# A change to a kernel

A Trainium2 kernel in Tile. Each change is traced through the code before it is run; then its result is given, and at the end why.

## The inputs

From the reference program:

~~~python
D_MODEL = 1024
BATCH = 1
SEQ = 1024
DEPTH = 1
GRID_W = 64
CTX_LEN = 256
CHUNK = 128
Q_BLOCK = 128
EPS = 1e-6
ROPE_THETA = 10000.0
N_MOD = 6
A_HEADS = 4
A_HEAD_DIM = 64
A_WIDTH = A_HEADS * A_HEAD_DIM
ATT_Q_HEADS = 8
ATT_KV_HEADS = 2
ATT_HEAD_DIM = 64
ATT_REP = ATT_Q_HEADS // ATT_KV_HEADS
ATT_WIDTH = ATT_Q_HEADS * ATT_HEAD_DIM
ATT_KV_WIDTH = ATT_KV_HEADS * ATT_HEAD_DIM
ATT_SCALE = ATT_HEAD_DIM ** -0.5
ROPE_AXIS_DIM = ATT_HEAD_DIM // 2
ROPE_AXIS_FREQS = ROPE_AXIS_DIM // 2
C_WIDTH = 256
D_MIX = A_WIDTH + ATT_WIDTH + C_WIDTH
D_FF = 2816
OFF_AU = 0
OFF_AV = OFF_AU + A_WIDTH
OFF_Q = OFF_AV + A_WIDTH
OFF_K = OFF_Q + ATT_WIDTH
OFF_V = OFF_K + ATT_KV_WIDTH
OFF_CB = OFF_V + ATT_KV_WIDTH
OFF_CC = OFF_CB + C_WIDTH
OFF_CH = OFF_CC + C_WIDTH
D_IN = OFF_CH + C_WIDTH
kernel_name = "hybrid_parallel_heads_diffusion_trunk"
_first_inputs = setup_inputs
~~~

## The kernel

This version passes the check below. Parts that the changes do not touch are left out, as marked.

~~~python
from contextlib import ExitStack
import concourse.bass as bass
import concourse.tile as tile
from concourse import mybir
from concourse.masks import make_identity
from concourse._compat import with_exitstack
F32 = mybir.dt.float32
F32R = mybir.dt.float32r
AF = mybir.ActivationFunctionType
ALU = mybir.AluOpType
AX = mybir.AxisListType
PSUM = bass.MemoryType.PSUM
P = 128
D = 1024
NT = 1024
NC_ = 256
NB8 = 18
NT2 = 11
NW4 = 6
AHEAD = 3
LATE = 6
KB = 8
DFF = 2816
NF = DFF // P
QD = 1
NQ = 1
PST = 3
GB0 = 10.3
AC0 = 11.3
WO0 = (11.5, 13, 15, 15.1)
X0 = ("c0 a0 b0 p0 e0 z0 a1 b1 p1 e1 z1", "c1 a2 b2 p2 e2 z2 a3 b3 p3 e3 z3", "")
PROG = "c0 T8+2 A5+2 a0 T9+2 b0 A6+2 A7+2 p0 e0 T0+1 A8+2 A9+2 F0+2 a1 T1+1 b1 p1 e1 T2+1 c1 T3+1 z0 A0+1 a2 b2 p2 a3 A1+1 z1 e2 T4+1 T5+1 A2+1 A3+1 z2 b3 T6+1 p3 e3 A4+1 z3 T7+1"
AVO = sorted((i + 1000 * int(t[3:]), int(t[1])) for i, t in enumerate(PROG.split()) if t[0] == "A")
AVF, AVL = AVO[0][1], AVO[-1][1]
CX = 1
NA = ("SS", "VV", "SS", "VV")
NBS = "SSSS"
NBC = "VVVV"
NCS = "SS"
NCC = "VV"
LXB = 6
# ... lines 42 to 44 left out
NPOS = 4
WKV = 3
DORD = ("m0", "x0", "x1", "s", "m1", "m2", "m3", "m4", "w", "m5")
ORD = ("SV", "", "")
GF = (0, 1)
QT = 3
NAV = 4
NAU = 4
FILL = 3
OFILL = 3
MLAG = 8
WOT = (0, 1, 2, 3)
OF0 = 3
PH = 4
EPS = 1e-6
@with_exitstack
def trunk(
    ctx: ExitStack,
    tc: tile.TileContext,
    x, c, cx, c_ctx, w_mod, b_mod, norm1_g, w_in, q_norm_g, k_norm_g,
    gmlp_w, gmlp_b, conv_c_w, w_out, norm2_g, ffn_up, ffn_conv_w, ffn_down,
    final_g, cos_t, sin_t, out,
):
    nc = tc.nc
    pinned = set()
    class Engine:
        def __init__(self, name, eng):
            self.name, self.eng = name, eng
        def __getattr__(self, op):
            fn = getattr(self.eng, op)
            def call(*a, **k):
                i = fn(*a, **k)
                return tc.keep_in_program_order(i) if self.name in pinned else i
            return call
    def order(names):
        pinned.clear()
        pinned.update(names)
    V, S = Engine("V", nc.vector), Engine("S", nc.scalar)
    G, T = Engine("G", nc.gpsimd), Engine("T", nc.tensor)
    def dma(o, i):
        return tc.keep_in_program_order(nc.sync.dma_start(o, i))
    def f(ap):
        return ap.bitcast(F32)
    def sub_lo(lo, src, hi):
        V.tensor_tensor(lo, src, f(hi), ALU.subtract)
    def pool(name, side=None):
        return tc.tile_pool(name=name, bufs=1, side=side, reuse_waits="tile")
    psb = {}
    def b1(name, n=512):
        pl, tag, bufs = psb["b1"]
        return pl.tile([P, n], F32, name=name, tag=tag, bufs=bufs)
    def b2(name):
        return psb["b2"].tile([P, 1024], F32, name=name, tag="b2", bufs=2)
    psp_ctx = ExitStack()
    psb["b1"] = (psp_ctx.enter_context(tc.tile_pool(name="psp", bufs=1, space=PSUM)), "b1", 8)
    const = ctx.enter_context(tc.tile_pool(name="const", bufs=1))
    wrp = ctx.enter_context(tc.tile_pool(name="wrp", bufs=1))
    big = ctx.enter_context(tc.tile_pool(name="big", bufs=1))
    def raw(name):
        return wrp.tile([P, 1024], F32, name=name, tag="wr", bufs=4)
    def b8(name, shape, dt=F32R):
        return big.tile(shape, dt, name=name, tag="b8", bufs=NB8)
    ident = const.tile([P, P], F32, name="ident")
    make_identity(nc, ident)
    sm = [const.tile([P, 32], F32, name=f"sm{i}") for i in range(4)]
    mhalf = const.tile([P, 16], F32, name="mhalf")
    G.memset(mhalf, -0.5)
    def rstd_gen(ss, n, width, pl, name, eng=V):
        v = pl.tile([P, width], F32, name=f"v_{name}", tag="rs_v", bufs=4)
        y = pl.tile([P, width], F32, name=f"y_{name}", tag="rs_y", bufs=4)
        t = pl.tile([P, width], F32, name=f"t_{name}", tag="rs_t", bufs=4)
        r = pl.tile([P, width], F32, name=f"r_{name}", tag="rs_r", bufs=4)
        eng.tensor_scalar(v, ss, 1.0 / n, EPS, ALU.mult, ALU.add)
        G.tensor_tensor(y, v, mhalf[:, 0:width], ALU.pow)
        yield r
        eng.tensor_tensor(t, v, y, ALU.mult)
        eng.tensor_tensor(t, t, y, ALU.mult)
        eng.tensor_scalar(t, t, -0.5, 1.5, ALU.mult, ALU.add)
        eng.tensor_tensor(r, y, t, ALU.mult)
    def rstd_from(*a):
        g = rstd_gen(*a)
        r = next(g)
        next(g, None)
        return r
    vrc = raw("vrc")[:, 0:P]
    vr = raw("vr")[:, 0:P]
    dma(vrc[0:8, :], c)
    dma(vrc[8:16, :], c_ctx)
    rows = {"c": 0, "cc": 8}
    at = 16
    small = []
    for nm, ap, n in (
        ("bm", b_mod, 48), ("n1", norm1_g, 8),
        ("n2", norm2_g, 8), ("cw", conv_c_w, 6), ("gb", gmlp_b, 4),
    ):
        small.append((vr[at - 16:at - 16 + n, :], ap))
        rows[nm] = at
        at += n
    NV = at
    vT = const.tile([P, NV], F32, name="vT")
# ... lines 145 to 147 left out
    def vec(nm, i):
        return vT[:, rows[nm] + i:rows[nm] + i + 1]
    sc_e = const.tile([P, 16], F32, name="sc_e")
    scT = const.tile([P, 8, 2], F32, name="scT")
# ... lines 152 to 158 left out
    modA = const.tile([P, KB, 2], F32, name="modA")
    modB = const.tile([P, KB, 2], F32, name="modB")
    mod2 = const.tile([P, 3, KB], F32, name="mod2")
    A2 = const.tile([P, KB], F32, name="A2")
    ones = const.tile([P, 2], F32, name="ones")
    V.memset(ones, 1.0)
    PASS = ((0, 0), (0, 1), (1, 0))
    def split3(hi, lo, src):
        S.copy(hi, src)
        sub_lo(lo, src, hi)
    kvq = ctx.enter_context(tc.tile_pool(name="kvq", bufs=1))
    KC = kvq.tile([P, 2, 2, NC_], F32R, name="KC", tag="kc", bufs=1)
    VC = kvq.tile([P, 2, 2, P], F32R, name="VC")
    bm1 = const.tile([P, KB], F32, name="bm1")
    def vecs2():
        pv = b1("pv2")
        T.transpose(pv[:, 0:NV - 16], vr[0:NV - 16, :], ident[0:NV - 16, 0:NV - 16])
        V.tensor_copy(vT[:, 16:NV], pv[:, 0:NV - 16])
        bm = rows["bm"]
        V.tensor_scalar(bm1, vT[:, bm + 8:bm + 16], 1.0, None, ALU.add)
    sel = const.tile([4, 2], F32, name="sel")
# ... lines 180 to 214 left out
    mlast = []
    def mod_run(js, acc, lag):
        n, at = 0, []
        for j in js:
            for half in range(2):
                for _ in mod_tail(j, half, acc(f"mac{j}{half}")):
                    n += 1
                    yield
                    if at and n >= at[0] + lag:
                        at.pop(0)
                        mlast.pop(0)()
                at.append(n)
        while mlast:
            n += 1
            yield
            if n >= at[0] + lag:
                at.pop(0)
                mlast.pop(0)()
    def fill(n):
        for _ in range(n):
            next(mfill, None)
# ... lines 236 to 238 left out
    def scores(tb, g):
        hf, i = tb // 4, tb % 4
# ... lines 241 to 243 left out
        def ctx_mm(pr):
            sc = box["sc"] = tps["pst"].tile([P, 2, NC_], F32, name=f"sc{tb}{g}{pr}", tag="sc",
                                      bufs=1)
            for j in range(2):
                lq = Qt[hf][g][:, 2 * pr + j, i * P:(i + 1) * P]
                for l in range(2):
                    T.matmul(sc[:, j, :], lq, KC[:, g, l, :], start=l == 0, stop=l == 1)
            V.tensor_reduce(st[:, 4 + 2 * pr:6 + 2 * pr], sc, axis=AX.X, op=ALU.max,
                            negate=True)
        def lat_mm(h, n):
            if n == 0:
                box["sl"] = tps["pst"].tile([P, NT], F32, name=f"sl{tb}{g}{h}", tag="sl", bufs=2)
            sl = box["sl"]
            lq = Qt[hf][g][:, h, i * P:(i + 1) * P]
            for l in range(2):
                T.matmul(sl[:, n * 512:(n + 1) * 512], lq,
                         Kt[g][:, l, n * 512:(n + 1) * 512], start=l == 0, stop=l == 1)
        def v(n, h):
            return st[:, 4 * n + h:4 * n + h + 1]
        def top(h):
            V.tensor_reduce(v(0, h), box["sl"], axis=AX.X, op=ALU.max, negate=True)
            V.tensor_tensor(v(2, h), v(0, h), v(1, h), ALU.min)
            box["sl", h] = box["sl"]
        def soft(h):
            if h == 0:
                if (tb, g) == (0, 0):
                    box["pc"] = raw("pc00").rearrange("p (h n) -> p h n", h=4)
                else:
                    box["pc"] = tps["tp"].tile([P, 4, NC_], F32, name=f"pc{tb}{g}", tag="pc",
# ... lines 273 to 281 left out
        def norm(h):
            V.tensor_tensor(v(5, h), v(3, h), v(4, h), ALU.add)
            V.reciprocal(v(6, h), v(5, h))
            for t_ in (box["pc"][:, h, :], pl[h + 1]):
                G.tensor_scalar(t_, t_, v(6, h), 1.0, ALU.mult, ALU.mult)
        ops = {"c": ctx_mm, "a": lambda h: lat_mm(h, 0), "b": lambda h: lat_mm(h, 1),
               "p": top, "e": soft, "z": norm}
        def item(t):
            for o in t.split():
                ops[o[0]](int(o[1]))
        return item, pl
    h_ctx = ExitStack()
    hp = h_ctx.enter_context(tc.tile_pool(name="hp", bufs=1))
    def pp_tile(name, h):
        if h:
            return b8(name, [P, 2, NT], F32)
        return hp.tile([P, 2, NT], F32, name=name, tag="h0", bufs=2)
    with ExitStack() as p_ctx:
        wk = p_ctx.enter_context(tc.tile_pool(name="wk", bufs=1))
        def ws(name):
            return wk.tile([P, 2, 256], F32R, name=name, tag="ws", bufs=12)
        def w1k(name, n=256, dt=F32, tag="w1k", bufs=6):
            return wk.tile([P, n], dt, name=name, tag=tag, bufs=bufs)
        ss1 = wk.tile([P, 10], F32, name="ss1")
        def load_x(name, src, i):
            t_ = b8(f"{name}{i}", [P, 2, 1024], F32)
            for j in range(2):
                r0 = (2 * i + j) * P
                dma(t_[:, j, :], src[r0:r0 + P, :])
            return [t_[:, j, :] for j in range(2)]
        def norm_x(*a):
            for _ in norm_gen(*a):
                pass
        def norm_gen(tiles, at, nm, sq, sc):
            n = len(tiles)
            jnk = {e: wk.tile([P, 1024], mybir.dt.bfloat16, name=f"jnk{nm}{e}", tag="ws", bufs=12)
# ... lines 318 to 323 left out
                    V.scalar_tensor_tensor(jnk["V"], t_, 1.0, t_, ALU.mult, ALU.mult,
                                           accum_out=acc)
# ... lines 326 to 334 left out
                    (V if sc[i] == "V" else G).tensor_scalar(t_, t_, r[:, i:i + 1], 1.0, ALU.mult,
                                                             ALU.mult)
        hT = [[hp.tile([P, 4, 512], F32R, name=f"hT0_{i}", tag="h0", bufs=2) if i < 2 else
               b8(f"hT0_{i}", [P, 4, 512]) for i in range(4)],
              [None] * 4]
        def hsl(half, kb, lo):
            return hT[half][2 * lo + kb // 4][:, kb % 4, :]
        tmph = {}
        def x_tr(nm, tiles, kb):
            pt = b1(f"pt{nm}{kb}")
            for i, t_ in enumerate(tiles):
                T.transpose(pt[:, i * P:(i + 1) * P], t_[:, kb * P:(kb + 1) * P], ident)
            return pt
# ... lines 348 to 360 left out
        def w_load(col):
            rs = []
            for hf in range(2):
                r = raw(f"wi{col}_{hf}").rearrange("p (k n) -> p k n", k=4)
                dma(r, w_in[hf * 512:(hf + 1) * 512, col:col + 256]
                    .rearrange("(k p) n -> p k n", p=P))
                rs.append(r)
            return rs
        def w_group(col, rs=None):
            res, rs = [], rs or w_load(col)
            def part(q):
                hi, lo = ws(f"wih{col}_{q}"), ws(f"wil{col}_{q}")
                src = rs[q // 2][:, 2 * (q % 2):2 * (q % 2) + 2, :]
                S.copy(hi, src)
                sub_lo(lo, src, hi)
                res.append((hi, lo))
            def rest():
                part(2)
                part(3)
# ... lines 380 to 382 left out
        c4 = wk.tile([P, KB, 4], F32R, name="c4")
# ... lines 384 to 386 left out
        def gemv_load(kb):
            wt = b8(f"wm_{kb}", [P, 2, KB, P], F32)
            for j in range(2):
                w_ = wt[:, j]
                dma(w_, w_mod[:, j * D + kb * P:j * D + (kb + 1) * P]
                    .rearrange("(k p) n -> p k n", p=P))
            wraw[kb] = wt
        whl = {}
        def gsplit(kb, j):
            if kb >= KB or kb in GF:
                return
            if j == 0:
                whl[kb] = [b8(f"wm{l}_{kb}", [P, KB, 2 * P]) for l in range(2)]
            hl = whl[kb]
            split3(hl[0][:, :, j * P:(j + 1) * P], hl[1][:, :, j * P:(j + 1) * P],
                   wraw[kb][:, j])
# ... lines 403 to 417 left out
        def mod_kb(kb, pm):
            n, sl = (2, ident[0:2, 0:2]) if kb in GF else (4, sel)
            ms = w1k(f"ms{kb}")[0:n, :]
            S.copy(ms, pm[0:n, 0:256])
            for j in range(2):
                T.matmul(pm[:, 256 + 2 * j:258 + 2 * j], ms[:, j * P:(j + 1) * P], sl,
                         start=True, stop=True)
            V.tensor_scalar(modB[:, kb, :], pm[:, 256:258], vec("bm", kb), None, ALU.add)
            V.tensor_scalar(modA[:, kb, :], pm[:, 258:260], bm1[:, kb:kb + 1], vec("n1", kb),
                            ALU.add, ALU.mult)
        def lhs_tok(tb):
            return lambda kb, l: hsl(tb // 4, kb, l)[:, (tb % 4) * P:(tb % 4 + 1) * P]
        def k_mm(pt, lhs, w, kb):
            for a, b in PASS:
                T.matmul(pt, lhs(kb, a), w(kb, b),
                         start=kb == 0 and a == b, stop=kb == KB - 1 and a == 1)
        def tok_mm(pt, lhs, w):
            for kb in range(KB):
                k_mm(pt, lhs, w, kb)
# ... lines 437 to 450 left out
        def hx(kb):
            px = x_tr("a", xt[0], kb)
            h_evac("a", px, 512, kb, 0, hsl(0, kb, 0), hsl(0, kb, 1), HI0[kb])
        def kk(kb):
            for tb in range(4):
                k_mm(pts[tb], lhs_tok(tb), w_kv, kb)
        def load_b():
            if len(xt) == 1:
                xt.append(load_x("xb", x[512:1024, :], 0) + load_x("xb", x[512:1024, :], 1))
        bgen = []
        def norm_b(t=None):
            if not bgen:
                bgen.extend(norm_gen(xt[1][i:i + 2], 4 + i, f"b{i}", NBS[i:i + 2], NBC[i:i + 2])
                            for i in (0, 2))
            for i in range(2):
                if t is None:
                    for _ in bgen[i]:
                        pass
# ... lines 469 to 516 left out
        def rope_tables():
            for i in range(2):
                G.tensor_tensor(rt[:, i, 0], csn[:, 0],
                                gqk[:, i, :].unsqueeze(1).broadcast_to([P, 8, 64]), ALU.mult)
                for a in range(2):
                    def hv(ap):
                        return ap.rearrange("p b (x s e) -> p b x s e", x=2, s=2)[:, :, :, a, :]
                    gs = gqk[:, i, :].rearrange("p (x s e) -> p x s e", x=2, s=2)[:, :, 1 - a, :]
                    G.tensor_tensor(hv(rt[:, i, 1]), hv(csn[:, 1]),
                                    gs.unsqueeze(1).broadcast_to([P, 8, 2, 16]), ALU.mult)
        def head_pre(src_ps, nh, nm):
            n = nh * 64
            q0 = w1k(f"q0_{nm}", tag="kd", bufs=5)[:, 0:n]
            sq = w1k(f"sq_{nm}")[:, 0:n]
            S.copy(q0, src_ps)
            S.activation(sq, src_ps, AF.Square)
            return q0, sq
        def head_rope(q0, sq, nh, gi, nm, tb):
            ssq = wk.tile([P, nh], F32, name=f"ssq_{nm}", tag="ssq", bufs=6)
# ... lines 536 to 557 left out
        def dup(ap):
            return ap.unsqueeze(2).broadcast_to([P, 2, 2, 64])
        pend = []
        def flush(keep):
            while len(pend) > keep:
                pend.pop(0)()
        def kv_pre(pt, nm, vdst):
            pre = head_pre(pt[:, 0:128], 2, f"k{nm}")
            v3 = pt[:, 128:256].rearrange("p (g d) -> p g d", g=2)
            split3(vdst[:, :, 0:64], vdst[:, :, 64:128], v3)
            return pre
# ... lines 569 to 575 left out
            def tail():
                pk = b1(f"pk{nm}")
                for g in range(2):
                    T.transpose(pk[:, g * P:(g + 1) * P], kd[:, g * P:(g + 1) * P], ident)
                for g in range(2):
                    hi, lo = kdst(g)
                    split3(hi, lo, pk[:, g * P:(g + 1) * P])
            pend.append(tail)
        def k_lat(tb):
            return lambda g: (Kt[g][:, 0, tb * P:(tb + 1) * P], Kt[g][:, 1, tb * P:(tb + 1) * P])
        def k_ctx(tb):
            return lambda g: (KC[:, g, 0, tb * P:(tb + 1) * P], KC[:, g, 1, tb * P:(tb + 1) * P])
        Vt = b8("V", [P, 8, 2, P])
        chains = []
        for tb in range(4):
# ... lines 591 to 596 left out
        def c_x(kb):
            if not hC:
                Kt[:] = [b8(f"K{g}", [P, 2, 1024]) for g in range(2)]
                hC.extend(b8(f"hC{i}", [P, KB, NC_]) for i in range(2))
            px = x_tr("c", xc, kb)
            h_evac("c", px, NC_, kb, 1, hC[0][:, kb, :], hC[1][:, kb, :], HI2[kb])
        for kb in range(KB + 2):
# ... lines 604 to 614 left out
        for kb in range(CX, 2):
            c_x(kb)
        kv_post(*chains.pop(0))
        for tb in range(4, 8):
# ... lines 619 to 622 left out
        for kb in range(2, KB + 2):
# ... lines 624 to 633 left out
        for tb in range(2):
            pre = kv_pre(pts[tb], f"c{tb}", VC[:, tb])
            chains.append((pre, f"c{tb}", None, k_ctx(tb)))
        def d_part(pt, w, j, hf, kbs):
            for kb in kbs:
                for a, b in PASS:
                    T.matmul(pt, w(kb, a)[:, j * P:(j + 1) * P], hsl(hf, kb, b),
                             start=kb == 0 and a == b, stop=kb == KB - 1 and a == 1)
        order("")
        macc = b8("macc", [P, 4, 512], F32)
        mfill = mod_run((0,), lambda nm: macc[:, int(nm[-1]), :], 2)
        QUAD = [(j, hf) for j in range(2) for hf in range(2)]
        def d_run(nm, w):
            pts = [b1(f"p{nm}{j}{hf}") for j, hf in QUAD[:2]]
            for kbs in (range(4), range(4, KB)):
                for pt, (j, hf) in zip(pts, QUAD):
                    d_part(pt, w, j, hf, kbs)
                    if kbs[0]:
                        yield pt
            for j, hf in QUAD[2:]:
                pt = b1(f"p{nm}{j}{hf}")
                d_part(pt, w, j, hf, range(KB))
                yield pt
        def t_run(nm, w, n):
            pts = [b1(f"p{nm}{tb}", 256) for tb in range(n)]
            for kbs in (range(4), range(4, KB)):
                for tb in range(n):
                    for kb in kbs:
                        k_mm(pts[tb], lhs_tok(tb), w, kb)
                    if kbs[0]:
                        yield pts[tb]
            for tb in range(n, 8):
                pt = b1(f"p{nm}{tb}", 256)
                tok_mm(pt, lhs_tok(tb), w)
                yield pt
        ch = b8("ch", [P, 2, 1024], F32)
        w_q = [None, None]
        for i, ((j, hf), pt) in enumerate(zip(QUAD, d_run("ch", w_ch))):
# ... lines 672 to 690 left out
                def q_mid(hg=hg, q3=q3, rb=rb):
                    next(hg, None)
                    V.tensor_tensor(q3, q3, rb, ALU.mult)
# ... lines 694 to 699 left out
                def q_tail(q3=q3, tb=tb, dst=Qt[hf][g][:, :, i * P:(i + 1) * P]):
                    pq = b1(f"pqt{g}{tb}")
                    for h in range(4):
                        T.transpose(pq[0:64, h * P:(h + 1) * P], q3[:, h, :], ident)
                    pq3 = pq[0:64].rearrange("p (h t) -> p h t", h=4)
                    S.copy(dst[0:64], pq3)
                    sub_lo(dst[64:128], pq3, dst[0:64])
# ... lines 707 to 715 left out
        for i, ((j, hf), pt) in enumerate(zip(QUAD, d_run("cc", w_cc))):
# ... lines 717 to 736 left out
        def ln(tb, pt):
# ... lines 738 to 740 left out
            mu = wk.tile([P, 4], F32, name=f"mu{tb}", tag="ssq", bufs=6)
# ... lines 742 to 747 left out
            var = wk.tile([P, 4], F32, name=f"var{tb}", tag="ssq", bufs=6)
# ... lines 749 to 755 left out
        for tb, pt in enumerate(t_run("av", w_av, NAV)):
# ... lines 757 to 772 left out
        for tb, pt in enumerate(t_run("au", w_au, NAU)):
# ... lines 774 to 794 left out
        def a_tr(j, hf):
            pt = b1(f"pa{j}{hf}")
            for i in range(4):
                T.transpose(pt[:, i * P:(i + 1) * P], u[:, hf * 4 + i, j * P:(j + 1) * P], ident)
            S.copy(aT[:, j, hf * 512:(hf + 1) * 512], pt)
        for j, hf in QUAD:
            a_tr(j, hf)
        QUAD[1:3] = QUAD[2:0:-1]
        for i, ((j, hf), pt) in enumerate(zip(QUAD, d_run("cb", w_cb))):
            sl = cmT[:, j, hf * 512:(hf + 1) * 512]
            V.tensor_tensor(sl, sl, pt, ALU.mult)
            if i == 1:
# ... lines 807 to 809 left out
                pst = tps["pst"] = ps_ctx.enter_context(
                    tc.tile_pool(name="pst", bufs=1, space=PSUM, reuse_waits="tile"))
# ... lines 812 to 815 left out
    gbp = ctx.enter_context(tc.tile_pool(name="gbp", bufs=1, side="right", reuse_waits="tile"))
    gB = [gbp.tile([P, 1024], F32, name="gB0", tag="gB0", bufs=1), None]
    def make_gB0():
        for half in range(2):
            pb = b1(f"pgb0{half}")
            for q in range(4):
                col = mod2[:, 0, 4 * half + q:4 * half + q + 1]
                T.matmul(pb[:, q * P:(q + 1) * P], col.broadcast_to([P, P]), ident,
                         start=True, stop=True)
            S.copy(gB[0][:, half * 512:(half + 1) * 512], pb)
    acm = [None, None]
    def make_acm(hf, tiles):
        for i, src in ((0, aT), (2, cmT)):
            split3(tiles[0][:, i:i + 2, :], tiles[1][:, i:i + 2, :],
                   src[:, :, hf * 512:(hf + 1) * 512])
        acm[hf] = tiles
    wos = []
    def w_out_part(i):
        n2, q = i // 4, i % 4
        r = raw(f"wo{i}").rearrange("p (k n) -> p k n", k=2)
        dma(r, w_out[q * 256:(q + 1) * 256, n2 * 512:(n2 + 1) * 512]
            .rearrange("(k p) n -> p k n", p=P))
        for kk in range(2):
            G.tensor_tensor(r[:, kk, :], r[:, kk, :], gB[0][:, n2 * 512:(n2 + 1) * 512], ALU.mult)
        t_ = b8(f"wos{i}", [P, 2, 2, 512])
        split3(t_[:, 0], t_[:, 1], r)
        wos.append(t_)
    with t_ctx:
# ... lines 844 to 846 left out
        EV = [(GB0, make_gB0),
              (AC0, lambda: make_acm(0, [b8(f"acm0{l}", [P, 4, 512]) for l in range(2)]))]
        EV += [(w, lambda: w_out_part(len(wos))) for w in WO0]
        def av(tb, g, pl):
            hf, i = tb // 4, tb % 4
            box = {}
            def tr_step(kb):
                tr = pst.tile([P, 512], F32, name=f"tr{tb}{g}{kb}", tag="tr", bufs=2)
                for h in range(4):
                    src = pl[0][:, h, kb * P:(kb + 1) * P] if kb < 2 else \
                        pl[h + 1][:, (kb - 2) * P:(kb - 1) * P]
                    T.transpose(tr[:, h * P:(h + 1) * P], src, ident)
                ph = tp.tile([P, 512], F32R, name=f"ph{tb}{g}{kb}", tag="ph", bufs=PH)
                pw = tp.tile([P, 512], F32R, name=f"pw{tb}{g}{kb}", tag="pw", bufs=PH)
                split3(ph, pw, tr)
                box[kb] = (ph, pw)
            def av_step(kb):
                if kb == AVF:
                    box["acc"] = pst.tile([P, 512], F32, name=f"acc{tb}{g}", tag="acc", bufs=1)
                acc = box["acc"]
                ph, pw = box.pop(kb)
                vv = VC[:, kb, g, :] if kb < 2 else Vt[:, kb - 2, g, :]
                T.matmul(acc, vv, ph, start=kb == AVF, stop=False)
                T.matmul(acc, vv, pw, start=False, stop=kb == AVL)
            def fin(_):
                acc = box["acc"]
                sh = tp.tile([64, 512], F32, name=f"sh{tb}{g}", tag="sh", bufs=1)
                S.copy(sh, acc[64:128, :])
                af = tp.tile([P, 2, P], F32, name=f"af{tb}{g}", tag="af", bufs=1)
                a4 = acc[0:64, :].rearrange("p (i e t) -> p i e t", i=2, e=2)
# ... lines 877 to 881 left out
                G.tensor_scalar(hi, af, 1.0, 1.0, ALU.mult, ALU.mult)
                G.tensor_tensor(lo, af, f(hi), ALU.subtract)
            return tr_step, av_step, fin
        xs, vs = {}, {0: av(0, 0, pl0)}
        prog = PROG.split()
        for n in range(len(prog), 20 * len(prog)):
            u_, at = n // len(prog), n % len(prog)
            if at == 0 and u_ < 16:
                xs[u_], pl = scores(u_ // 2, u_ % 2)
                vs[u_] = av(u_ // 2, u_ % 2, pl)
            t = prog[at]
            if t[0] in "TAF":
                k, d = t[1:].split("+")
                if 0 <= u_ - int(d) < 16:
                    vs[u_ - int(d)]["TAF".index(t[0])](int(k))
            elif u_ < 16:
                xs[u_](t)
            for e, f_ in EV:
                if n == int(e * len(prog)):
                    f_()
    def psum_main():
        ps_ctx.close()
        psm = ctx.enter_context(tc.tile_pool(name="psm", bufs=1, space=PSUM, reuse_waits="tile"))
        psb["b1"] = (psm, "b1", 8)
    drp = ctx.enter_context(tc.tile_pool(name="drp", bufs=1, space=bass.MemoryType.DRAM))
    xf = ctx.enter_context(pool("xf", "right"))
    fx = ctx.enter_context(pool("fx"))
    ss2 = xf.tile([P, 8], F32, name="ss2")
    fcw = xf.tile([P, 132], F32, name="fcw")
    def t2(name, shape=(P, 512), dt=F32):
        return fx.tile(list(shape), dt, name=name, tag="t2", bufs=NT2)
    def w4(name, shape, dt=F32R):
        return fx.tile(shape, dt, name=name, tag="w4", bufs=NW4)
    x1t = [None] * 4
    def x1(tb):
        return x1t[tb // 2][:, tb % 2, :]
    x1d = [drp.tile([P, 1024], F32, name=f"x1d{tb}") for tb in range(8)]
    g2d = drp.tile([P, 1024], F32, name="g2d")
    gud = [drp.tile([P, 1024], F32, name=f"gud{j}") for j in range(NF)]
    make_acm(1, [b8(f"acm1{l}", [P, 4, 512]) for l in range(2)])
    def load_x1(tb):
        if tb < 8:
            if tb % 2 == 0:
                x1t[tb // 2] = b8(f"x1_{tb}", [P, 2, 1024], F32)
            dma(x1(tb), x[tb * P:(tb + 1) * P, :])
    load_x1(0)
    load_x1(1)
    def mixl(kb, l, tb):
        hf, i = tb // 4, tb % 4
        if kb < 2:
            t_ = acm[hf][l][:, kb, :]
        elif kb < 6:
            t_ = att[hf][l][:, kb - 2, :]
        else:
            t_ = acm[hf][l][:, kb - 4, :]
        return t_[:, i * P:(i + 1) * P]
    def o_mm(n2, tb):
        pt = b1(f"po{n2}{tb}")
        for kb in range(KB):
            w_ = wos[4 * n2 + kb // 2]
            for a, b in PASS:
                T.matmul(pt, mixl(kb, a, tb), w_[:, b, kb % 2, :],
                         start=kb == 0 and a == b, stop=kb == KB - 1 and a == 1)
        sl = x1(tb)[:, n2 * 512:(n2 + 1) * 512]
        V.tensor_tensor(sl, sl, pt, ALU.add)
    rs2 = {}
    xs = {}
    def stats2(tb):
        jk = t2(f"jk{tb}", (P, 1024), mybir.dt.bfloat16)
        S.activation(jk, x1(tb), AF.Square, accum_out=ss2[:, tb:tb + 1])
        rs2[tb] = rstd_from(ss2[:, tb:tb + 1], D, 1, xf, f"n2_{tb}")
        dma(x1d[tb], x1(tb))
    def norm2(tb, xh):
        V.tensor_scalar(xh, x1(tb), rs2[tb], None, ALU.mult)
        xs[tb] = xh
    def h_raw(hf, kb, dst):
        pt = b1(f"p2_{hf}{kb}")
        for i in range(4):
            T.transpose(pt[:, i * P:(i + 1) * P], xs[4 * hf + i][:, kb * P:(kb + 1) * P], ident)
        S.activation(dst, pt, AF.Identity, bias=mod2[:, 1, kb:kb + 1], scale=A2[:, kb:kb + 1])
    Hm = {}
    def h_split(m, i, src, on):
        if i % 2 == 0:
            Hm[m, i // 2] = b8(f"H{m}_{i}", [P, 2, 2, 512])
        hi, lo = [Hm[m, i // 2][:, i % 2, l, :] for l in range(2)]
        if on == "G":
            G.tensor_scalar(hi, src, 1.0, 1.0, ALU.mult, ALU.mult)
        else:
            S.copy(hi, src)
        sub_lo(lo, src, hi)
    raw0 = [None, None]
    def h_first(kb):
        i, s_ = kb // 2, kb % 2
        if kb % 4 == 0:
            raw0[i // 2] = b8(f"raw0_{i}", [P, 2, 2, 512], F32)
        dst = raw0[i // 2][:, i % 2, s_, :]
        h_raw(0, kb, dst)
        h_split(("B11", "B21")[s_], i, dst, "G")
    b12 = {}
    def h_second(kb):
        i, s_ = kb // 2, kb % 2
        b12[s_] = t2(f"b{s_}_{i}")
        h_raw(1, kb, b12[s_])
    def h_comb(i):
        b11, b21 = [raw0[i // 2][:, i % 2, s_, :] for s_ in range(2)]
        h_split("B22", i, b12[1], "S")
        c1, c3 = t2(f"c1_{i}"), t2(f"c3_{i}")
        V.tensor_tensor(c1, b12[0], b11, ALU.subtract)
        h_split("T1", i, c1, "S")
        V.tensor_tensor(c1, b12[1], c1, ALU.subtract)
        h_split("T2", i, c1, "S")
        G.tensor_tensor(c3, b12[1], b12[0], ALU.subtract)
        h_split("T3", i, c3, "G")
        G.tensor_tensor(c1, b21, c1, ALU.subtract)
        h_split("T4", i, c1, "S")
    mfill = mod_run((1, 2, 3), lambda nm: t2(nm), MLAG)
    for tb in range(8):
        load_x1(tb + 2)
        if tb == PST:
            psum_main()
        if tb < PST:
            psb["b1"] = (pst, "sl", 2) if tb % 3 else (pst, "sc", 1)
        o_mm(0, tb)
        if tb >= OF0:
            fill(OFILL)
        if tb in WOT:
            w_out_part(len(wos))
    fcr = raw("fcr").rearrange("p (h n) -> p h n", h=8)[0:66]
    for hh in range(2):
        dma(fcr[:, hh, :], ffn_conv_w[hh * 66:(hh + 1) * 66, :])
    for tb in range(4):
        o_mm(1, tb)
        stats2(tb)
        fill(OFILL)
    V.scalar_tensor_tensor(A2, mod2[:, 2, :], 1.0, vT[:, rows["n2"]:rows["n2"] + 8],
                           ALU.add, ALU.mult)
    xh0 = [b8(f"xh0{i}", [P, 2, 1024], F32) for i in range(2)]
    for i in range(4):
        norm2(i, xh0[i // 2][:, i % 2, :])
    for tb in range(4, 8):
        o_mm(1, tb)
        stats2(tb)
        if tb > 4:
            for kb in range((tb - 5) * 3, min(8, (tb - 4) * 3)):
                h_first(kb)
    fill(99)
    pf = b1("pf")
    for hh in range(2):
        T.transpose(pf[:, hh * 66:(hh + 1) * 66], fcr[:, hh, :], ident[0:66, 0:66])
    V.tensor_copy(fcw, pf[:, 0:132])
    def up_load(n):
        rs = []
        for s_ in range(2):
            r = raw(f"wu{n}_{s_}").rearrange("p (c i n) -> p c i n", c=2, n=P)
            for c_, cb in enumerate((n, NF + n)):
                dma(r[:, c_], ffn_up[:, cb * P:(cb + 1) * P]
                    .rearrange("(i s p) n -> s p i n", p=P, s=2)[s_])
            rs.append(r)
        return rs[0][:, 0], rs[1][:, 0], rs[0][:, 1], rs[1][:, 1]
    class Pair:
        def __init__(self, n):
            self.n = n
            self.ps, self.m, self.w = {}, {}, {}
            self.a = None
            self.sum = {}
            self.u = None
        def load(self):
            if self.a is None:
                self.a = up_load(self.n)
        def s(self, nm):
            t_ = t2(f"{nm}_{self.n}")
            return t_.rearrange("p (i n) -> p i n", i=4)
        def weights(self, k):
            if k in self.w:
                return
            a11, a12, a21, a22 = self.a
            if k in ("M6", "M5", "M3") and not self.sum:
                s1 = self.sum["S1"] = self.s("S1")
                G.tensor_tensor(s1, a21, a22, ALU.add)
                s2 = self.sum["S2"] = self.s("S2")
                G.tensor_tensor(s2, s1, a11, ALU.subtract)
            if k == "M7":
                src = self.s("S3")
                G.tensor_tensor(src, a11, a21, ALU.subtract)
            elif k == "M3":
                src = self.s("S4")
                G.tensor_tensor(src, a12, self.sum["S2"], ALU.subtract)
            else:
                src = {"M1": a11, "M2": a12, "M4": a22, "M5": self.sum.get("S1"),
                       "M6": self.sum.get("S2")}[k]
            t_ = w4(f"w{k}_{self.n}", [P, 2, 4, P])
            S.copy(t_[:, 0], src)
            sub_lo(t_[:, 1], src, t_[:, 0])
            self.w[k] = t_
        BANK = {"M1": "X", "M2": "X", "M6": "Y", "M7": "Y", "M4": "Y", "M5": "Z", "M3": "Z"}
        RHS = {"M1": "B11", "M2": "B21", "M3": "B22", "M4": "T4", "M5": "T1", "M6": "T2",
               "M7": "T3"}
        def mm(self, k, steps=range(4)):
            self.weights(k)
            bk = self.BANK[k]
            if bk not in self.ps:
                self.ps[bk] = b1(f"p{bk}{self.n}")
            first = k in ("M1", "M6", "M5")
            ps, t_ = self.ps[bk], self.w[k]
            for i in steps:
                hm = Hm[self.RHS[k], i // 2]
                for a, b in PASS:
                    T.matmul(ps, t_[:, a, i, :], hm[:, i % 2, b, :],
                             start=first and i == 0 and a == b,
                             stop=i == 3 and a == 1, skip_group_check=not first)
            if 3 in steps:
                getattr(self, "after_" + k)()
        def uu(self):
            if self.u is None:
                self.u = b8(f"u{self.n}", [P, 2, 1024], F32)
            return self.u
        def after_M1(self):
            self.m["1"] = t2(f"m1_{self.n}")
            S.copy(self.m["1"], self.ps["X"])
        def after_M2(self):
            S.copy(self.uu()[:, 0, 0:512], self.ps["X"])
        def after_M6(self):
            self.m["u2"] = t2(f"u2_{self.n}")
            V.tensor_tensor(self.m["u2"], self.m["1"], self.ps["Y"], ALU.add)
        def after_M5(self):
            pass
        def after_M7(self):
            u3 = t2(f"u3_{self.n}")
            V.tensor_tensor(u3, self.m["1"], self.ps["Y"], ALU.add)
            V.tensor_tensor(self.uu()[:, 1, 512:1024], u3, self.ps["Z"], ALU.add)
        def after_M4(self):
            V.tensor_tensor(self.uu()[:, 1, 0:512], self.m["1"], self.ps["Y"], ALU.add)
        def after_M3(self):
            V.tensor_tensor(self.uu()[:, 0, 512:1024], self.m["u2"], self.ps["Z"], ALU.add)
            self.finish()
        def finish(self):
            n, u_ = self.n, self.u
            if n % 2:
                ya = kvq.tile([P, 1024], F32, name=f"ya{n}", tag="kc", bufs=1)
                yg = gbp.tile([P, 1024], F32, name=f"yg{n}", tag="gB0", bufs=1)
            else:
                y = b8(f"y{n}", [P, 2, 1024], F32)
                ya, yg = y[:, 0, :], y[:, 1, :]
            for cb, y_, src in ((NF + n, yg, u_[:, 1, :]), (n, ya, u_[:, 0, :])):
                S.activation(y_, src, AF.Copy, scale=fcw[:, 44 + cb:45 + cb])
                V.scalar_tensor_tensor(y_[:, 1:], src[:, :-1], fcw[:, cb:cb + 1], y_[:, 1:],
                                       ALU.mult, ALU.add)
                V.scalar_tensor_tensor(y_[:, :-1], src[:, 1:], fcw[:, 88 + cb:89 + cb],
                                       y_[:, :-1], ALU.mult, ALU.add)
            S.activation(yg, yg, AF.Silu)
            G.tensor_tensor(ya, ya, yg, ALU.mult)
            dma(gud[n], ya)
    pr = [Pair(n) for n in range(NF)]
    xh1 = [b8(f"xh1{i}", [P, 2, 1024], F32) for i in range(2)]
    for i in range(4):
        norm2(4 + i, xh1[i // 2][:, i % 2, :])
    for n in range(2):
        pr[n].load()
    for n in range(2):
        pr[n].weights("M1")
    for i, (n, k) in enumerate(((0, "M1"), (1, "M1"), (0, "M2"), (1, "M2"))):
        h_second(2 * i)
        h_second(2 * i + 1)
        h_comb(i)
        pr[n].mm(k)
    for i in range(4):
        for n in range(2):
            for k in ("M6", "M5"):
                pr[n].mm(k, range(i, i + 1))
    seq = [(0, "M7"), (1, "M7"), (2, "M1"), (2, "M6"), (0, "M4"), (0, "M3"), (2, "M5"),
           (1, "M4"), (1, "M3"), (2, "M2"), (2, "M7")]
    for n in range(3, NF):
        seq += [(n, "M1"), (n, "M6"), (n, "M5"), (n - 1, "M4"), (n - 1, "M3"), (n, "M2"),
                (n, "M7")]
    seq += [(NF - 1, "M4"), (NF - 1, "M3")]
    def up_step(at):
        for n_, k_ in seq[at:at + AHEAD]:
            pr[n_].load()
            pr[n_].weights(k_)
        n, k = seq[at]
        if k == "M3" and n + 2 < NF:
            pr[n + 2].load()
        pr[n].mm(k)
    for at in range(len(seq) - 2):
        up_step(at)
    jo = None
    gl2 = b8("gl2", [P, 2, 1024], F32)
    gB[1] = gl2[:, 0, :]
    dma(gB[1], g2d)
    def d_load(j, hf, gt, wt):
        g = t2(f"g{j}{hf}")
        dma(g, gud[j][:, hf * 512:(hf + 1) * 512])
        S.copy(gt[:, 0, :], g)
        sub_lo(gt[:, 1, :], g, gt[:, 0, :])
        r = raw(f"wd{j}{hf}")
        dma(r, ffn_down[j * P:(j + 1) * P, :])
        G.tensor_tensor(r, r, gB[1], ALU.mult)
        S.copy(wt[:, 0, :], r)
        sub_lo(wt[:, 1, :], r, wt[:, 0, :])
        return gt, wt
    po = {}
    def d_mm(j, i, n2, tiles):
        if (i, n2) not in po:
            po[i, n2] = b1(f"pd{i}{n2}")
        gt, wt = tiles
        for a, b in PASS:
            T.matmul(po[i, n2], gt[:, a, i * P:(i + 1) * P], wt[:, b, n2 * 512:(n2 + 1) * 512],
                     start=j == 0 and a == b, stop=j == NF - 1 and a == 1)
    def x1_load(tb):
        if tb % 2 == 0:
            x1t[tb // 2] = b8(f"x1r_{tb}", [P, 2, 1024], F32)
        dma(x1(tb), x1d[tb])
    def evac(tb, n2):
        sl = x1(tb)[:, n2 * 512:(n2 + 1) * 512]
        V.tensor_tensor(sl, sl, po.pop((tb % 4, n2)), ALU.add)
    def final(tb):
        ssf = xf.tile([P, 1], F32, name=f"ssf{tb}", tag="ssf", bufs=2)
        S.activation(jo[:, 1, :], x1(tb), AF.Square, accum_out=ssf)
        r = rstd_from(ssf, D, 1, xf, f"fin{tb}")
        for n2 in range(2):
            cs = slice(n2 * 512, (n2 + 1) * 512)
            V.scalar_tensor_tensor(x1(tb)[:, cs], x1(tb)[:, cs], r, fg[:, cs],
                                   ALU.mult, ALU.mult)
            dma(out[tb * P:(tb + 1) * P, cs], x1(tb)[:, cs])
    ss7 = xf.tile([P, 3], F32, name="ss7")
    def final_half(n2, cs):
        sl = x1(7)[:, cs]
        if n2 == 0:
            S.activation(jo[:, 1, cs], sl, AF.Square, accum_out=ss7[:, 0:1])
            G.tensor_tensor(sl, sl, fg[:, cs], ALU.mult)
            return
        V.scalar_tensor_tensor(jo[:, 1, cs], sl, 1.0, sl, ALU.mult, ALU.mult,
                               accum_out=ss7[:, 1:2])
        V.tensor_tensor(ss7[:, 2:3], ss7[:, 0:1], ss7[:, 1:2], ALU.add)
        r = rstd_from(ss7[:, 2:3], D, 1, xf, "fin7")
        V.scalar_tensor_tensor(sl, sl, r, fg[:, cs], ALU.mult, ALU.mult)
        S.activation(x1(7)[:, 0:512], x1(7)[:, 0:512], AF.Copy, scale=r)
        for q in range(2):
            dma(out[7 * P:8 * P, q * 512:(q + 1) * 512], x1(7)[:, q * 512:(q + 1) * 512])
    BOTH = [(i, n2) for i in range(4) for n2 in range(2)]
    def wd_tile(j, hf):
        return b8(f"wd{j}{hf}", [P, 2, 1024])
    for j in range(NF):
        ts = d_load(j, 0, w4(f"gt{j}0", [P, 2, 512]), wd_tile(j, 0))
        for i, n2 in BOTH:
# ... lines 1227 to 1238 left out
    for j in range(NF):
# ... lines 1240 to 1248 left out
        if j < NF - LATE:
            for i, n2 in BOTH:
                d_mm(j, i, n2, ts)
        else:
            late.append(ts)
        if j == NF - LATE - 2:
            for tb in range(4, 8):
                x1_load(tb)
    for i in range(4):
        for n2 in range(2):
            for k, ts in enumerate(late):
                d_mm(NF - LATE + k, i, n2, ts)
            evac(4 + i, n2)
            if i == 3:
# ... lines 1263 to 1265 left out
_INS = ["x", "c", "ctx", "c_ctx", "w_mod", "b_mod", "norm1_g", "w_in", "q_norm_g", "k_norm_g",
        "gmlp_w", "gmlp_b", "conv_c_w", "w_out", "norm2_g", "ffn_up", "ffn_conv_w", "ffn_down",
        "final_g"]
_SHAPES = {
# ... lines 1270 to 1272 left out
    "conv_c_w": (6, 128), "w_out": (1024, 1024), "norm2_g": (8, 128), "ffn_up": (1024, 5632),
    "ffn_conv_w": (132, 128), "ffn_down": (2816, 1024), "final_g": (1024,),
}
def _rope():
    import numpy as np
    n, w, fr = 1024, 64, 16
    pos = np.stack([np.arange(n) // w, np.arange(n) % w], axis=1).astype(np.float32)
    inv = np.power(10000.0, -2.0 * np.arange(fr) / 32).astype(np.float32)
    ang = (pos[:, :, None] * inv).astype(np.float32).astype(np.float64)
    cs, sn = np.cos(ang), np.sin(ang)
    cos = np.stack([cs, cs], axis=2).reshape(n, 64).astype(np.float32)
    sin = np.stack([-sn, sn], axis=2).reshape(n, 64).astype(np.float32)
    return cos, sin
def kernel(**inputs):
    import numpy as np
    import concourse.bacc as bacc
    from concourse.bass_utils import run_bass_kernel_spmd
    nc = bacc.Bacc("TRN2", target_bir_lowering=False, num_devices=1,
                   dynamic_dma_scratch_size=1024)
    arrays, args = {}, []
    data = [(n, np.ascontiguousarray(inputs[n]).reshape(_SHAPES[n])) for n in _INS]
    cos, sin = _rope()
    data += [("cos_t", cos), ("sin_t", sin)]
    for name, a in data:
        arrays[f"in_{name}"] = a
        args.append(nc.dram_tensor(f"in_{name}", a.shape, mybir.dt.from_np(a.dtype),
                                   kind="ExternalInput").ap())
    args.append(nc.dram_tensor("out_x", (NT, D), F32, kind="ExternalOutput").ap())
# ... lines 1301 to 1305 left out
~~~

## The check

Each version is built for the chip and then run in the instruction-level simulator with its race detector on. The run must end, and the outputs must be finite and agree with the reference within bounds. A version can fail by a data race, a semaphore race, a deadlock, NaN or inf, wrong values, a read of memory that it has not written, or a refusal by the build. The simulator fills memory that was never written with NaN and refuses most reads of bytes that still belong to an earlier tile. Tile gives a tile its slot at its first write; tiles of one tag take their slots in the order in which the code first writes them, while other ready work may be reordered; a deadlock over slots is found when the kernel is built. The race detector takes semaphore waits and drains, with what follows from them, as order. Queue order serves between TensorE's matmuls and transposes, except in the row-tile case below; on another engine it does not order a compute instruction's write after an earlier compute instruction's read, whatever the distance. It also counts as data races, when nothing orders them, two engines on one PSUM bank and 32-partition quadrant, reads included; two matmuls from different row tiles of one tiling mode into one bank and quadrant; and two Pool instructions in which different Q7 cores both read or both write the same 16 partitions, the cores being counted from each operand's start partition. A wait on an engine's compute instruction covers its earlier compute instructions. Most reads of SBUF or PSUM bytes last written under another tensor's name are refused, padding included.

## Change 1, to the kernel above

~~~diff
--- before.py
+++ after.py
@@ -15,8 +15,9 @@
 NT = 1024
 NC_ = 256
 NB8 = 18
-NT2 = 11
-NW4 = 6
+NT2 = 7
+NW4 = 7
+NWR = 3
 AHEAD = 3
 LATE = 6
 KB = 8
@@ -101,7 +102,7 @@
     wrp = ctx.enter_context(tc.tile_pool(name="wrp", bufs=1))
     big = ctx.enter_context(tc.tile_pool(name="big", bufs=1))
     def raw(name):
-        return wrp.tile([P, 1024], F32, name=name, tag="wr", bufs=4)
+        return wrp.tile([P, 1024], F32, name=name, tag="wr", bufs=NWR)
     def b8(name, shape, dt=F32R):
         return big.tile(shape, dt, name=name, tag="b8", bufs=NB8)
     ident = const.tile([P, P], F32, name="ident")
@@ -910,6 +911,8 @@
     fcw = xf.tile([P, 132], F32, name="fcw")
     def t2(name, shape=(P, 512), dt=F32):
         return fx.tile(list(shape), dt, name=name, tag="t2", bufs=NT2)
+    def wx(name):
+        return fx.tile([P, 1024], F32, name=name, tag="wx", bufs=3)
     def w4(name, shape, dt=F32R):
         return fx.tile(shape, dt, name=name, tag="w4", bufs=NW4)
     x1t = [None] * 4
@@ -977,15 +980,21 @@
         dst = raw0[i // 2][:, i % 2, s_, :]
         h_raw(0, kb, dst)
         h_split(("B11", "B21")[s_], i, dst, "G")
-    b12 = {}
-    def h_second(kb):
-        i, s_ = kb // 2, kb % 2
-        b12[s_] = t2(f"b{s_}_{i}")
-        h_raw(1, kb, b12[s_])
+    ht = {}
+    def h_second(i):
+        if i % 2 == 0:
+            t_ = b8(f"ht{i}", [P, 4, 512], F32)
+            ht[i] = [t_[:, q, :] for q in range(4)]
+        else:
+            t_ = [kvq.tile([P, 2, 512], F32, name=f"hta{i}", tag="kc", bufs=1),
+                  gbp.tile([P, 2, 512], F32, name=f"htb{i}", tag="gB0", bufs=1)]
+            ht[i] = [t_[q // 2][:, q % 2, :] for q in range(4)]
+        for s_ in range(2):
+            h_raw(1, 2 * i + s_, ht[i][s_])
     def h_comb(i):
         b11, b21 = [raw0[i // 2][:, i % 2, s_, :] for s_ in range(2)]
+        b12, (c1, c3) = ht[i][0:2], ht[i][2:4]
         h_split("B22", i, b12[1], "S")
-        c1, c3 = t2(f"c1_{i}"), t2(f"c3_{i}")
         V.tensor_tensor(c1, b12[0], b11, ALU.subtract)
         h_split("T1", i, c1, "S")
         V.tensor_tensor(c1, b12[1], c1, ALU.subtract)
@@ -994,45 +1003,10 @@
         h_split("T3", i, c3, "G")
         G.tensor_tensor(c1, b21, c1, ALU.subtract)
         h_split("T4", i, c1, "S")
-    mfill = mod_run((1, 2, 3), lambda nm: t2(nm), MLAG)
-    for tb in range(8):
-        load_x1(tb + 2)
-        if tb == PST:
-            psum_main()
-        if tb < PST:
-            psb["b1"] = (pst, "sl", 2) if tb % 3 else (pst, "sc", 1)
-        o_mm(0, tb)
-        if tb >= OF0:
-            fill(OFILL)
-        if tb in WOT:
-            w_out_part(len(wos))
-    fcr = raw("fcr").rearrange("p (h n) -> p h n", h=8)[0:66]
-    for hh in range(2):
-        dma(fcr[:, hh, :], ffn_conv_w[hh * 66:(hh + 1) * 66, :])
-    for tb in range(4):
-        o_mm(1, tb)
-        stats2(tb)
-        fill(OFILL)
-    V.scalar_tensor_tensor(A2, mod2[:, 2, :], 1.0, vT[:, rows["n2"]:rows["n2"] + 8],
-                           ALU.add, ALU.mult)
-    xh0 = [b8(f"xh0{i}", [P, 2, 1024], F32) for i in range(2)]
-    for i in range(4):
-        norm2(i, xh0[i // 2][:, i % 2, :])
-    for tb in range(4, 8):
-        o_mm(1, tb)
-        stats2(tb)
-        if tb > 4:
-            for kb in range((tb - 5) * 3, min(8, (tb - 4) * 3)):
-                h_first(kb)
-    fill(99)
-    pf = b1("pf")
-    for hh in range(2):
-        T.transpose(pf[:, hh * 66:(hh + 1) * 66], fcr[:, hh, :], ident[0:66, 0:66])
-    V.tensor_copy(fcw, pf[:, 0:132])
     def up_load(n):
         rs = []
         for s_ in range(2):
-            r = raw(f"wu{n}_{s_}").rearrange("p (c i n) -> p c i n", c=2, n=P)
+            r = (raw(f"wu{n}_0") if s_ == 0 else wx(f"wu{n}_1")).rearrange("p (c i n) -> p c i n", c=2, n=P)
             for c_, cb in enumerate((n, NF + n)):
                 dma(r[:, c_], ffn_up[:, cb * P:(cb + 1) * P]
                     .rearrange("(i s p) n -> s p i n", p=P, s=2)[s_])
@@ -1045,34 +1019,40 @@
             self.a = None
             self.sum = {}
             self.u = None
+        def s(self, nm):
+            return t2(f"{nm}_{self.n}").rearrange("p (i n) -> p i n", i=4)
+        def split(self, k, src):
+            t_ = self.w[k] = w4(f"w{k}_{self.n}", [P, 2, 4, P])
+            S.copy(t_[:, 0], src)
+            sub_lo(t_[:, 1], src, t_[:, 0])
         def load(self):
             if self.a is None:
-                self.a = up_load(self.n)
-        def s(self, nm):
-            t_ = t2(f"{nm}_{self.n}")
-            return t_.rearrange("p (i n) -> p i n", i=4)
-        def weights(self, k):
+                self.a = dict(zip(("A11", "A12", "A21", "A22"), up_load(self.n)))
+        def prep(self):
+            if self.sum:
+                return
+            self.load()
+            a_ = self.a
+            self.weights("M1", True)
+            s1 = self.sum["M5"] = self.s("S1")
+            G.tensor_tensor(s1, a_["A21"], a_["A22"], ALU.add)
+            G.tensor_tensor(a_["A21"], a_["A11"], a_["A21"], ALU.subtract)
+            G.tensor_tensor(a_["A11"], s1, a_["A11"], ALU.subtract)
+            self.sum["M7"], self.sum["M6"] = a_["A21"], a_["A11"]
+        def weights(self, k, first=False):
             if k in self.w:
                 return
-            a11, a12, a21, a22 = self.a
-            if k in ("M6", "M5", "M3") and not self.sum:
-                s1 = self.sum["S1"] = self.s("S1")
-                G.tensor_tensor(s1, a21, a22, ALU.add)
-                s2 = self.sum["S2"] = self.s("S2")
-                G.tensor_tensor(s2, s1, a11, ALU.subtract)
-            if k == "M7":
-                src = self.s("S3")
-                G.tensor_tensor(src, a11, a21, ALU.subtract)
-            elif k == "M3":
-                src = self.s("S4")
-                G.tensor_tensor(src, a12, self.sum["S2"], ALU.subtract)
-            else:
-                src = {"M1": a11, "M2": a12, "M4": a22, "M5": self.sum.get("S1"),
-                       "M6": self.sum.get("S2")}[k]
-            t_ = w4(f"w{k}_{self.n}", [P, 2, 4, P])
-            S.copy(t_[:, 0], src)
-            sub_lo(t_[:, 1], src, t_[:, 0])
-            self.w[k] = t_
+            if not first:
+                self.prep()
+            if k in self.w:
+                return
+            a_ = self.a
+            if k == "M3":
+                self.weights("M2")
+                G.tensor_tensor(a_["A12"], a_["A12"], a_["A11"], ALU.subtract)
+                self.sum[k] = a_["A12"]
+            src = {"M1": "A11", "M2": "A12", "M4": "A22"}.get(k)
+            self.split(k, a_[src] if src else self.sum[k])
         BANK = {"M1": "X", "M2": "X", "M6": "Y", "M7": "Y", "M4": "Y", "M5": "Z", "M3": "Z"}
         RHS = {"M1": "B11", "M2": "B21", "M3": "B22", "M4": "T4", "M5": "T1", "M6": "T2",
                "M7": "T3"}
@@ -1132,16 +1112,51 @@
             G.tensor_tensor(ya, ya, yg, ALU.mult)
             dma(gud[n], ya)
     pr = [Pair(n) for n in range(NF)]
+    mfill = mod_run((1, 2, 3), lambda nm: t2(nm), MLAG)
+    for tb in range(8):
+        load_x1(tb + 2)
+        if tb == PST:
+            psum_main()
+        if tb < PST:
+            psb["b1"] = (pst, "sl", 2) if tb % 3 else (pst, "sc", 1)
+        o_mm(0, tb)
+        if tb >= OF0:
+            fill(OFILL)
+        if tb in WOT:
+            w_out_part(len(wos))
+    fcr = wx("fcr").rearrange("p (h n) -> p h n", h=8)[0:66]
+    for hh in range(2):
+        dma(fcr[:, hh, :], ffn_conv_w[hh * 66:(hh + 1) * 66, :])
+    for tb in range(4):
+        o_mm(1, tb)
+        stats2(tb)
+        fill(OFILL)
+    V.scalar_tensor_tensor(A2, mod2[:, 2, :], 1.0, vT[:, rows["n2"]:rows["n2"] + 8],
+                           ALU.add, ALU.mult)
+    for n in range(2):
+        pr[n].load()
+    for n in range(2):
+        pr[n].weights("M1", True)
+        pr[n].weights("M2", True)
+    xh0 = [b8(f"xh0{i}", [P, 2, 1024], F32) for i in range(2)]
+    for i in range(4):
+        norm2(i, xh0[i // 2][:, i % 2, :])
+    for tb in range(4, 8):
+        o_mm(1, tb)
+        stats2(tb)
+        if tb > 4:
+            for kb in range((tb - 5) * 3, min(8, (tb - 4) * 3)):
+                h_first(kb)
+    fill(99)
+    pf = b1("pf")
+    for hh in range(2):
+        T.transpose(pf[:, hh * 66:(hh + 1) * 66], fcr[:, hh, :], ident[0:66, 0:66])
+    V.tensor_copy(fcw, pf[:, 0:132])
     xh1 = [b8(f"xh1{i}", [P, 2, 1024], F32) for i in range(2)]
     for i in range(4):
         norm2(4 + i, xh1[i // 2][:, i % 2, :])
-    for n in range(2):
-        pr[n].load()
-    for n in range(2):
-        pr[n].weights("M1")
     for i, (n, k) in enumerate(((0, "M1"), (1, "M1"), (0, "M2"), (1, "M2"))):
-        h_second(2 * i)
-        h_second(2 * i + 1)
+        h_second(i)
         h_comb(i)
         pr[n].mm(k)
     for i in range(4):
@@ -1156,11 +1171,12 @@
     seq += [(NF - 1, "M4"), (NF - 1, "M3")]
     def up_step(at):
         for n_, k_ in seq[at:at + AHEAD]:
-            pr[n_].load()
             pr[n_].weights(k_)
         n, k = seq[at]
-        if k == "M3" and n + 2 < NF:
-            pr[n + 2].load()
+        if k == "M2" and n + 1 < NF:
+            pr[n + 1].prep()
+        if k == "M4" and n + 3 < NF:
+            pr[n + 3].load()
         pr[n].mm(k)
     for at in range(len(seq) - 2):
         up_step(at)
@@ -1173,7 +1189,7 @@
         dma(g, gud[j][:, hf * 512:(hf + 1) * 512])
         S.copy(gt[:, 0, :], g)
         sub_lo(gt[:, 1, :], g, gt[:, 0, :])
-        r = raw(f"wd{j}{hf}")
+        r = (raw, wx)[j % 2](f"wd{j}{hf}")
         dma(r, ffn_down[j * P:(j + 1) * P, :])
         G.tensor_tensor(r, r, gB[1], ALU.mult)
         S.copy(wt[:, 0, :], r)
@@ -1288,7 +1304,7 @@
     import concourse.bacc as bacc
     from concourse.bass_utils import run_bass_kernel_spmd
     nc = bacc.Bacc("TRN2", target_bir_lowering=False, num_devices=1,
-                   dynamic_dma_scratch_size=1024)
+                   dynamic_dma_scratch_size=512)
     arrays, args = {}, []
     data = [(n, np.ascontiguousarray(inputs[n]).reshape(_SHAPES[n])) for n in _INS]
     cos, sin = _rope()
~~~

### Trace

1. Hunks in order.
 - `NT2` 11→7, `NW4` 6→7, new `NWR = 3`; `raw` (tag "wr") 4→3 slots.
 - New `wx`: tag "wx", 3 slots of 4 KiB in `fx`.
 - `h_second`/`h_comb`: temporaries leave "t2" for a "b8" tile (i even) or for "kc" plus "gB0" (i odd).
 - The o_mm/stats2 stretch moves below `Pair`; `fcr` goes to `wx`; `up_load` takes one `raw` and one `wx`.
 - `Pair`: `prep`, sums built in place in the loaded weights; `weights` gains `first`.
 - M1 and M2 weights of pairs 0 and 1 are split before xh0.
 - `up_step`: `prep` ahead at M2, load of n+3 at M4.
 - `d_load` alternates raw/wx; DMA scratch 1024→512.

2. Space in the feed-forward phase, bytes per partition.
 - wr 3×4096 = 12288; b8 18×8192 = 147456; kc 4096 + VC 2048; gB0 4096; t2 7×2048 = 14336; wx 12288; w4 7×4096 = 28672. Sum 225280.
 - Printed `xf` tiles padded to 32: 32 + 544 + 16×32 + 64 + 32 = 1184.
 - Printed `const` tiles: ident 512, four sm 512, mhalf 64, vT 384, sc_e, scT, modA and modB 64 each, mod2 96, four small ones 128; 1952.
 - With 512 of scratch: 228928 of 229376, which leaves at most 448. Tiles in the left-out lines are not counted; the printed sum is tight but within the limit. With the old scratch the same sum would be at least 64 over, so the last hunk belongs to this budget. Earlier phases shrink by 4 KiB.

3. Does "b8" with 18 slots hold the extra ht0 and ht2?
 - When xh1 is written: raw0 ×2, B11 and B21 ×2 each, xh1 ×2 = 8.
 - i=0: ht0 and B22, T1 to T4: 14. i=1: none new; raw0_0 has its last read in `h_comb(1)`, ht0 in `h_comb(0)`.
 - i=2: those two are free, so 12 remain; ht2 makes 13, five more H tiles 18. Then `pr[0].mm("M2")` takes u0; ht2's last reads are the T3 and T4 splits of `h_comb(2)`, already issued, so u0 gets that slot.
 - i=3: raw0_2 and xh1 finish, and u1 fits. No release depends on a later instruction.

4. "kc" and "gB0". ht1 takes KC's slot; KC's last reads are in `ctx_mm`, in the attention program that ends earlier. gB0's readers are the `w_out_part` multiplies; eight calls, four at `WO0` and four in `tb in WOT`, all before. ht3 follows ht1, whose last reads are in `h_comb(1)`; ya1 and yg1 come in `finish` of pair 1, after `h_comb(3)`. Sizes match: [P,2,512] F32 is 4 KiB. b12[0] and b12[1] are written by `h_raw`, c1 and c3 by V and G, before any read under these names.

5. "t2" at seven slots.
 - mod_run(1,2,3) makes at most six `mac` tiles in all, and `jk` is one at a time. `mod_tail` is partly left out; its acc tiles come through the given callable.
 - Start: m1_0, m1_1, S1_0, S1_1, u2_0, u2_1 = 6.
 - seq at=0: lookahead reaches (2,M1), whose `prep` makes S1_2; live m1_0, m1_1, u2_0, u2_1, S1_2 = 5. u3_0, then u3_1 come and go. at=2 adds m1_2, 6. at=3 adds u2_2, 7; S1_2 is still live because M5_2 is split at at=4. Exactly seven, no eighth before (0,M4) and (0,M3) drop m1_0 and u2_0.
 - Middle: m1 and u2 of n-1 and n, plus S1 or u3: five to six. Last: m1_21, u2_21 and `g`. It fits throughout.

6. "w4" at seven: the start holds M1 and M2 of two pairs, 4. By the interleaved M6/M5 loop those four matmuls are issued; four new ones follow. In seq the lookahead is three tiles, and `prep`'s M1 is one of them. `gt` tiles meet at most M4_21 and M3_21.

7. Raw and wx in the up phase. Pairs 0, 1, 2 fill three raws; wx holds fcr, wu0_1, wu1_1, and wu2_1 takes fcr's slot, whose last read is the `pf` transpose, earlier. At (0,M4), index 4, lookahead first issues M4_0, M3_0 and M5_2; only then `pr[3].load()`. Pair 0's A11 last feeds M3's subtraction, A21 the M7 split, A12 M3, A22 M4: all issued. (1,M4) loads 4 likewise; (18,M4) loads 21 last. Every `prep` at M2 of n finds n+1 loaded. At index len-3 the lookahead covers M4_21 and M3_21, so the down loads can take those slots.

8. In-place arithmetic. Is an original overwritten before use? `prep` first runs `self.weights("M1", True)`, so A11 is split. S1 = A21+A22; then A21 := A11−A21 (S3); then A11 := S1−A11 (S2). A11 is still original for S3. M3 calls `self.weights("M2")` before A12 := A12−A11 (S4). M4 reads untouched A22. These match the removed formulas; the zip order equals the old tuple. The S copy and V `sub_lo` reads precede the G writes on other engines; Tile tracks write-after-read on the tile, and G's own read of A21 followed by its write gets the same tracking. Each Pool operand starts at partition 0, so cores keep their own 16 partitions, as the Trainium skill's GPSIMD page describes. No PSUM operand goes to G.

9. Moved stretch. M1 and M2 splits need only the two loads. A2, xh0 and h_first keep their order; the removed allocations carried no manual waits. `fcr` writes 66 partitions, and only those are transposed.

10. Raw at three in the first phase: vrc, vr, then two per `w_load`, with `rest()` holding the second raw of a group. vrc and vr, then one w_load, need vrc freed before the fourth raw; its reader is in left-out lines, as are the places of `w_load` calls. A preload of two groups at once would need four. The printed lines show no such call; pc00 is alone by unit 0, and the wo parts start at 11.5. This stays open without a visible cycle.

11. Weighing. Nothing printed produces a wrong value, an unordered access or an over-full tag. The remaining risks are a cycle over "wr" in unseen lines (met at build) and the margin of at most 448 bytes. The riskiest visible new access is the in-place A11 overwrite, closed by `self.weights("M1", True)` and by A21 being formed first; the tightest tag, "t2" at u2_2, closes at exactly seven. The forecast is a pass.

Verdict before the run: it passes the check (chance of passing: 77 in 100).

### Result

The version passed the check.

## Why change 1 passed

A near version deadlocked:

~~~text
DeadlockException: Deadlock detected!
Tile wu1_1_6844 (needed by I-6845, InstDMACopy from kernel.py::86) is waiting for a slot of tag 'wr' of pool 'wrp' (bufs=3); all of that tag's slots are held by wu0_0_6835, wu0_1_6838, wu1_0_6841.
Tile p2_14_7231 (needed by I-7232, InstMatmult from kernel.py::77) is waiting for a slot of tag 'b1' of pool 'psm' (bufs=8); all of that tag's slots are held by p2_10_7114, p2_11_7121, p2_12_7175, p2_13_7182, pX0_7159, pX1_7215, pgb10_7091, pgb11_7097.
If the tiles on a line above must be live at the same time, raise bufs= for their tag or give some of them another tag.
  line 1304, in kernel: with tile.TileContext(nc) as tc:
~~~

From that version to this one (the hunks that bear on the fault; 6 others are left out):

~~~diff
--- before.py
+++ after.py
@@ -912,4 +912,6 @@
     def t2(name, shape=(P, 512), dt=F32):
         return fx.tile(list(shape), dt, name=name, tag="t2", bufs=NT2)
+    def wx(name):
+        return fx.tile([P, 1024], F32, name=name, tag="wx", bufs=3)
     def w4(name, shape, dt=F32R):
         return fx.tile(shape, dt, name=name, tag="w4", bufs=NW4)
@@ -999,5 +1007,5 @@
         rs = []
         for s_ in range(2):
-            r = raw(f"wu{n}_{s_}").rearrange("p (c i n) -> p c i n", c=2, n=P)
+            r = (raw(f"wu{n}_0") if s_ == 0 else wx(f"wu{n}_1")).rearrange("p (c i n) -> p c i n", c=2, n=P)
             for c_, cb in enumerate((n, NF + n)):
                 dma(r[:, c_], ffn_up[:, cb * P:(cb + 1) * P]
@@ -1020,24 +1028,30 @@
         def load(self):
             if self.a is None:
-                self.a = up_load(self.n)
+                self.a = dict(zip(("A11", "A12", "A21", "A22"), up_load(self.n)))
         def prep(self):
             if self.sum:
                 return
             self.load()
-            a11, a12, a21, a22 = self.a
-            for k, nm, x_, y_, op in (("M5", "S1", a21, a22, ALU.add),
-                                      ("M6", "S2", "M5", a11, ALU.subtract),
-                                      ("M3", "S4", a12, "M6", ALU.subtract),
-                                      ("M7", "S3", a11, a21, ALU.subtract)):
-                t_ = self.sum[k] = self.s(nm)
-                G.tensor_tensor(t_, *[self.sum[v] if isinstance(v, str) else v
-                                      for v in (x_, y_)], op)
-            for k, src in (("M1", a11), ("M2", a12), ("M4", a22)):
-                if k not in self.w:
-                    self.split(k, src)
-        def weights(self, k):
-            self.prep()
-            if k not in self.w:
-                self.split(k, self.sum[k])
+            a_ = self.a
+            self.weights("M1", True)
+            s1 = self.sum["M5"] = self.s("S1")
+            G.tensor_tensor(s1, a_["A21"], a_["A22"], ALU.add)
+            G.tensor_tensor(a_["A21"], a_["A11"], a_["A21"], ALU.subtract)
+            G.tensor_tensor(a_["A11"], s1, a_["A11"], ALU.subtract)
+            self.sum["M7"], self.sum["M6"] = a_["A21"], a_["A11"]
+        def weights(self, k, first=False):
+            if k in self.w:
+                return
+            if not first:
+                self.prep()
+            if k in self.w:
+                return
+            a_ = self.a
+            if k == "M3":
+                self.weights("M2")
+                G.tensor_tensor(a_["A12"], a_["A12"], a_["A11"], ALU.subtract)
+                self.sum[k] = a_["A12"]
+            src = {"M1": "A11", "M2": "A12", "M4": "A22"}.get(k)
+            self.split(k, a_[src] if src else self.sum[k])
         BANK = {"M1": "X", "M2": "X", "M6": "Y", "M7": "Y", "M4": "Y", "M5": "Z", "M3": "Z"}
         RHS = {"M1": "B11", "M2": "B21", "M3": "B22", "M4": "T4", "M5": "T1", "M6": "T2",
@@ -1111,5 +1125,5 @@
         if tb in WOT:
             w_out_part(len(wos))
-    fcr = raw("fcr").rearrange("p (h n) -> p h n", h=8)[0:66]
+    fcr = wx("fcr").rearrange("p (h n) -> p h n", h=8)[0:66]
     for hh in range(2):
         dma(fcr[:, hh, :], ffn_conv_w[hh * 66:(hh + 1) * 66, :])
@@ -1123,6 +1137,6 @@
         pr[n].load()
     for n in range(2):
-        for k, q in (("M1", 0), ("M2", 1)):
-            pr[n].split(k, pr[n].a[q])
+        pr[n].weights("M1", True)
+        pr[n].weights("M2", True)
     xh0 = [b8(f"xh0{i}", [P, 2, 1024], F32) for i in range(2)]
     for i in range(4):
~~~

The tightest place is the early load of pairs 0 and 1, now ahead of xh0, with tag "wr" cut to three slots. The near version took both halves of each load from `raw`: four tiles for three slots. Its message says exactly that: wu1_1 waits while wu0_0, wu0_1 and wu1_0 hold them.

Those holders need later code to let go. The near `weights` ran `prep` only from the first `mm`, and its M4 split of pair 0 follows, in tag "w4", the early `pr[n].split(k, pr[n].a[q])`, whose M2 of pair 1 reads wu1_1. That closes a likely cycle for wu0_1. The links that hold wu0_0 and leave p2_14 without a "b1" slot are not named and pass partly through left-out lines.

Here `(raw(f"wu{n}_0") if s_ == 0 else wx(f"wu{n}_1"))` puts two tiles in "wr" and two in "wx", where fcr is the third. Neither load waits on the other pair. Pair 2 then takes the third `raw` and fcr's slot; pair 3 loads at (0,M4), after the lookahead has written pair 0's last reads.

The deciding rule comes from the message and the code: tiles of one tag live together must not exceed its `bufs`.

On a chip. No chip run of this version is shown, and a pass in the simulator leaves that open.

The trace in hindsight. The forecast was right. Step 7 decided it: pairs 0, 1 and 2 fill three raws, and fcr, wu0_1 and wu1_1 fill wx, the count the near version broke. Step 5 is false twice. "u2_0, u2_1 = 6" should be four at once: each S1 has its last read in the M5 split at i=0, before u2 is first written at i=3. "five to six" for the middle should be four, as M4 and M3 of n-1 precede `prep` of n+1, and the lookahead at M1 of n+1 splits M5 of n+1, the last read of its S1, before m1 of n+1 is written. Its peak of seven at u2_2 is right. Step 7 errs in a detail: with `AHEAD` at three, M4_0 is split at index 2 and M3_0 at index 3, so at index 4 only M5_2 is new; both still precede `pr[3].load()`. Step 10 rested on left-out lines; the pass settles that three raws suffice early, and that the unseen tiles of step 2 fit.

To carry over. When loads are moved earlier and a tag loses a slot, count the tiles of that tag alive before the first code that releases any, and check whether that release waits, through another tag's write order, on the load still lacking a slot.
